# A change to a kernel

A Trainium2 kernel in Tile. Each change is traced through the code before it is run; then its result is given, and at the end why.

## The inputs

From the reference program:

~~~python
D_MODEL = 1024
BATCH = 1
SEQ = 256
DEPTH = 2
GRID_W = 64
CTX_LEN = 256
N_MIXERS = 3
N_POOL_LAYERS = len(range(0, DEPTH, N_MIXERS))
N_DIFF_LAYERS = len(range(1, DEPTH, N_MIXERS))
N_NAT_LAYERS = len(range(2, DEPTH, N_MIXERS))
D_FF = ((8 * D_MODEL // 3 + 255) // 256) * 256
N_MOD = 9
POOL_WINDOWS = (2, 4, 8, 16)
POOL_GROUPS = len(POOL_WINDOWS)
POOL_GW = D_MODEL // POOL_GROUPS
DIFF_HEADS = 8
DIFF_HD = D_MODEL // DIFF_HEADS // 2
NAT_HEADS = 16
NAT_HD = D_MODEL // NAT_HEADS
NAT_WIN_ROWS = 8
NAT_WIN_COLS = 16
ROPE_THETA = 10000.0
Q_BLOCK = 128
NORM_EPS = 1e-6
HEAD_DIM = 64
N_A_LAYERS = DEPTH // 2
N_B_LAYERS = DEPTH - N_A_LAYERS
MEM_LEN = 256
MEM_HEADS = 4
MEM_W = MEM_HEADS * HEAD_DIM
RWKV_HEADS = (D_MODEL - MEM_W) // HEAD_DIM
RWKV_W = RWKV_HEADS * HEAD_DIM
DECAY_LORA = 64
AAA_LORA = 64
GATE_LORA = 128
RWKV_SHIFT_W = 3 * RWKV_W + DECAY_LORA + AAA_LORA + GATE_LORA
A_IN_W = RWKV_SHIFT_W + MEM_W
DIL_GROUP_HEADS = 4
BLOCK = 128
def setup_inputs(seed=0):
    out = dict(first_inputs(seed))
    for name, value in second_inputs(seed + 1).items():
        if name != "x":
            out[name + "_2"] = value
    return out
def setup_inputs(seed=0):
    import zlib
    import numpy as np
    out = dict(_drawn_inputs(seed))
    spreads = {}
    factors = {'ffn_pre_norm_2': 4.526,
     'mix_norm_2': 3.098,
     'ffn_post_norm_2': 5.571,
     'mem_norm_2': 8.0,
     'mem_q_norm_2': 8.0,
     'mem_k_norm_2': 8.0,
     'a_w_up_2': 4.593,
     'a_a0_2': 3.288,
     'a_kk_scale_2': 51.008,
     'a_k_a_2': 5.88,
     'a_lnx_g_2': 26.386,
     'a_lnx_b_2': 53.551,
     'b_q_norm_2': 8.0,
     'kv_norm_2': 8.0,
     'kv_k_norm_2': 8.0,
     'rel_bias_2': 12.093}
    for name, (base, spread) in spreads.items():
        noise = np.random.default_rng([zlib.crc32(name.encode()), seed]).standard_normal(out[name].shape)
        drawn = base * np.exp(spread * noise) if base else spread * noise
        out[name] = __import__('jax').numpy.asarray(drawn.astype(out[name].dtype))
    for name, factor in factors.items():
        out[name] = (out[name] * factor).astype(out[name].dtype)
    return out
~~~

## The kernel

This version passes the check below. Parts that the changes do not touch are left out, as marked.

~~~python
import math
from contextlib import ExitStack
import concourse.bass as bass
import concourse.tile as tile
from concourse import mybir
from concourse._compat import with_exitstack
F32 = mybir.dt.float32
F32R = mybir.dt.float32r
I32 = mybir.dt.int32
U8 = mybir.dt.uint8
AF = mybir.ActivationFunctionType
ALU = mybir.AluOpType
AX = mybir.AxisListType
# ... lines 14 to 16 left out
NC = 8
T = 256
# ... lines 19 to 27 left out
class Core:
# ... lines 29 to 35 left out
        self.rawp, self.whp, self.wlp = self.pool("rawp", 2), self.pool("whp", 3), self.pool("wlp", 3)
# ... lines 37 to 41 left out
    def pool(self, name, bufs, ctx=None, **k):
        return (ctx or self.ctx).enter_context(self.tc.tile_pool(name=name, bufs=bufs, **k))
    def stage(self, name, banks, level=2, **bufs):
# ... lines 45 to 48 left out
        sc = self.scopes[level] = ExitStack()
# ... lines 50 to 68 left out
    def load_first(self):
# ... lines 70 to 72 left out
        self.ident = self.cst.tile([128, 128], F32, name="ident")
        nc.sync.dma_start(out=self.ident, in_=self.a["ident"])
    def page(self, dt=F32, name="pg", n=512, role=None):
        role = role or ("g" if n > 272 else "hp")
        return self.pages[role].tile([128, n], dt, tag=role, name=name)
    def bank(self, name, role="s", n=512):
        pool, tag = self.banks[role]
        return pool.tile([128, n], F32, tag=tag, name=name)
    def mm(self, name):
        return self.bank(name, "m")
    def ms(self, name):
        return self.bank(name, "s")
    def sm(self, shape, name="sm", tag=None):
        return self.smp.tile(shape, F32, tag=tag or name, name=name)
    def wblk(self, src, n):
        nc = self.nc
        raw = self.rawp.tile([128, 2048], F32, tag="raw", name="raw")
        nc.sync.dma_start(out=raw[:, :n], in_=src)
        hi = self.whp.tile([128, 2048], F32R, tag="hi", name="whi")
        lo = self.wlp.tile([128, 2048], F32R, tag="lo", name="wlo")
        h = n // 2
        for s in (slice(0, h), slice(h, n)):
            nc.scalar.copy(out=hi[:, s], in_=raw[:, s])
            nc.vector.tensor_sub(lo[:, s], raw[:, s], hi[:, s].bitcast(F32))
        return hi, lo
    def mac3(self, out, wh, wl, xh, xl, start, stop):
        mmul = self.nc.tensor.matmul
        mmul(out, lhsT=wh, rhs=xh, start=start, stop=False)
        mmul(out, lhsT=wh, rhs=xl, start=False, stop=False)
        mmul(out, lhsT=wl, rhs=xh, start=False, stop=stop)
    def split(self, hi, lo, x):
        self.nc.scalar.copy(out=hi, in_=x)
        self.nc.vector.tensor_sub(lo, x, hi.bitcast(F32))
    def scaled_split(self, hi, lo, x, col):
        self.nc.scalar.mul(out=hi, in_=x, mul=col)
# ... lines 108 to 120 left out
    def stats(self, x, bc=True):
        nc = self.nc
        acc = self.page(name="acc", n=256, role="st")
        for k in range(NC):
            if k == 0:
                nc.scalar.square(out=acc, in_=x[k])
            else:
                q = self.page(name="sq", n=256, role="st")
                nc.scalar.square(out=q, in_=x[k])
                nc.vector.tensor_add(acc, acc, q)
        ps = self.ms("ssp")
        for t in range(2):
            nc.tensor.matmul(ps[:, t:t + 1], lhsT=acc[:, t * 128:(t + 1) * 128], rhs=self.ones[:, 0:1], start=True, stop=True)
        v = self.sm([128, 2], "st_v")
        nc.vector.tensor_scalar(out=v, in0=ps[:, 0:2], scalar1=1.0 / D, scalar2=EPS, op0=ALU.mult, op1=ALU.add)
        r = self.sm([128, 2], "st_r")
        self.rsqrt(r, v, 2)
        if not bc:
            return r, None
        dg = self.page(name="dg", n=256, role="st")
        for t in range(2):
            nc.vector.tensor_scalar(out=dg[:, t * 128:(t + 1) * 128], in0=self.ident, scalar1=r[:, t:t + 1], scalar2=None, op0=ALU.mult)
        pb = self.ms("rbp")
        nc.tensor.matmul(pb[:, 0:T], lhsT=self.ones, rhs=dg, start=True, stop=True)
        rb = self.page(name="rb", n=256, role="st")
        nc.scalar.copy(out=rb, in_=pb[:, 0:T])
        return r, rb
    def modulate(self, s, i, rb, A, B, xh, xl, sl=None):
# ... lines 149 to 160 left out
        for g, ps in ((0, pg), (1, pu)):
# ... lines 162 to 167 left out
        nc.scalar.copy(out=gh[:, sl], in_=sg[:, :n])
        nc.vector.tensor_sub(gl[:, sl], sg[:, :n], gh[:, sl].bitcast(F32))
    def ffn_first(self, s, x, w_in, w_out, gm, streams, post, lead=2, tail=2, fill=(), early=0):
# ... lines 171 to 173 left out
        parts = [slice(c, c + T) for c in streams]
# ... lines 175 to 222 left out
    def ada_setup(self):
# ... lines 224 to 226 left out
        self.sc = self.cst.tile([128, NC, 32], F32, name="sc")
# ... lines 228 to 230 left out
    def ada_steps(self, l, r, pools=()):
# ... lines 232 to 234 left out
        def step(k):
# ... lines 236 to 241 left out
                nc.tensor.matmul(box["ps"][32 * j:32 * j + 32, :], lhsT=self.sc[:, k, :], rhs=raw[:, j * 512:(j + 1) * 512],
                                 start=k == 0, stop=k == NC - 1, tile_position=(0, 32 * j))
            if k == NC - 1:
# ... lines 245 to 247 left out
                pt = self.ms("adt")
# ... lines 249 to 256 left out
    def vec(self, name, i=0, n=1):
        o = VEC[name] + i
        return self.vecs[:, o:o + n]
# ... lines 260 to 297 left out
    def diff_attention(self, s, xh, xl, norm1, wqkv, wo, gate):
# ... lines 299 to 313 left out
        def rope(out, ps):
            x = self.page(name="rx", n=256, role="qt")
            nc.scalar.copy(out=x, in_=ps)
            pr = self.mm("prot")
# ... lines 318 to 322 left out
        def fm(ps, w, e, sl):
            for k in range(NC):
                c = slice(k * 256 + e * 128, k * 256 + e * 128 + 128)
                self.mac3(ps, w[0][:, c], w[1][:, c], xh[k][:, sl], xl[k][:, sl], k == 0, k == NC - 1)
        def tm(ps, w, t):
# ... lines 328 to 332 left out
        for b in range(4):
            q, kt, v = {}, {}, {}
            wk = self.wblk(wqkv[4 + b], 2048)
            wq = self.wblk(wqkv[b], 2048)
# ... lines 337 to 362 left out
            po = self.bank("po", "a")
            l = self.sm([128, 4, 2], "al")
            for e in range(2):
                for t in range(2):
                    n = e * 2 + t
                    mx = self.sm([128, 2], "amx")
                    ex = []
                    for j in range(2):
                        ps = self.bank("psc", "a")
                        pr = slice(64 * j, 64 * j + 64)
# ... lines 373 to 383 left out
                    pt = self.bank("pat", "a")
# ... lines 385 to 406 left out
            pt = self.bank("pot", "a")
# ... lines 408 to 421 left out
    def first_block(self, s, loads):
# ... lines 423 to 444 left out
        def parts():
            return [self.page(F32R, "xh", role="x") for _ in range(NC)], [self.page(F32R, "xl", role="x") for _ in range(NC)]
        def post(i):
            st[i] = self.stats([t[i] for t in s])
        for l in range(2):
# ... lines 450 to 470 left out
            else:
# ... lines 472 to 478 left out
                x = parts()
                self.ffn_first(s, (mod_norm(1, 2, 6, x, "A12"), *x), w_in(1, 1), w_out(1, 1), (1, 8), (0,), post)
        for k in range(NC):
            nc.vector.scalar_tensor_tensor(out=s[k][0], in0=s[k][0], scalar=self.vec("final_g", k), in1=st[0][1], op0=ALU.mult, op1=ALU.mult)
    def gained(self, s, gain, role="x"):
        out = []
        for k in range(NC):
            p = self.page(F32R, "xg", role=role)
            self.scaled_split(p[:, 0:T], p[:, T:2 * T], s[k], gain(k))
            out.append((p[:, 0:T], p[:, T:2 * T]))
        return out
    def fm(self, ps, w, e, x, n=NC, wc=256):
        for k in range(n):
            c = slice(k * wc + e * 128, k * wc + e * 128 + 128)
            self.mac3(ps, w[0][:, c], w[1][:, c], *x[k], k == 0, k == n - 1)
    def tm(self, ps, w, t, x):
        for k in range(NC):
            c = slice(k * 256, k * 256 + 256)
            xt = [q[:, t * 128:t * 128 + 128] for q in x[k]]
            self.mac3(ps, *xt, w[0][:, c], w[1][:, c], k == 0, k == NC - 1)
    def ffn_second(self, s, gain, w_in, w_out, before=None):
        nc = self.nc
        x = self.gained(s, gain)
        rb = self.stats(s)[1]
        g = []
        for j in range(2 * HALF):
            w = self.wblk(w_in[j], 2048)
            pg, pu = self.mm("pg_"), self.bank("pu_", "f")
            self.fm(pg[:, :T], w, 0, x)
            self.fm(pu[:, :T], w, 1, x)
            m, mu = self.page(name="sg", n=256), self.page(name="su", n=256)
            nc.vector.tensor_tensor(out=m, in0=pg[:, :T], in1=rb, op=ALU.mult)
            nc.scalar.activation(out=m, in_=m, func=AF.Silu)
            nc.vector.tensor_tensor(out=mu, in0=pu[:, :T], in1=rb, op=ALU.mult)
            nc.vector.tensor_tensor(out=m, in0=m, in1=mu, op=ALU.mult)
            p = self.page(F32R, "g2")
            g.append((p[:, 0:T], p[:, T:2 * T]))
            self.split(*g[j], m)
        for d in range(NC):
            ps = self.bank("py", "f")
            for half in range(2):
                w = self.wblk(w_out[half * NC + d], HALF * 128)
                for k in range(HALF):
                    c = slice(k * 128, k * 128 + 128)
                    self.mac3(ps[:, :T], w[0][:, c], w[1][:, c], *g[half * HALF + k], half == 0 and k == 0, half == 1 and k == HALF - 1)
            nc.vector.scalar_tensor_tensor(out=s[d], in0=ps[:, :T], scalar=0.5, in1=s[d], op0=ALU.mult, op1=ALU.add)
    def head_kv(self, x, r, w, nb, role, tmp=None, bank="s"):
        nc = self.nc
        ks, vs = [], []
        for b in range(2 * nb):
            wb = w[b] if isinstance(w, list) else self.wblk(w[b], 2048)
            ps = self.mm("pkv")
            for t in range(2):
                self.tm(ps[:, t * T:t * T + T], wb, t, x)
            o = self.page(name="kvv", role=role if b >= nb else tmp)
            for t in range(2):
                nc.scalar.mul(out=o[:, t * T:t * T + T], in_=ps[:, t * T:t * T + T], mul=r[:, t:t + 1])
            if b >= nb:
                vs.append(o)
# ... lines 538 to 540 left out
            ss = self.sm([128, 8], "kss")
            nc.vector.reduce_sum(ss, sq.rearrange("p (h d) -> p h d", d=64), axis=AX.X)
            nc.vector.tensor_scalar(out=ss, in0=ss, scalar1=1.0 / 64, scalar2=EPS, op0=ALU.mult, op1=ALU.add)
            self.rsqrt(ss, ss, 8, "rh")
            nc.vector.tensor_tensor(out=o.rearrange("p (h d) -> p h d", d=64), in0=o.rearrange("p (h d) -> p h d", d=64),
                                    in1=ss.rearrange("p (h o) -> p h o", o=1).to_broadcast([128, 8, 64]), op=ALU.mult)
            pt = self.bank("pkt", bank)
            for e in range(2):
                for t in range(2):
                    nc.tensor.transpose(pt[:, e * T + t * 128:e * T + t * 128 + 128], o[:, t * T + e * 128:t * T + e * 128 + 128], self.ident)
            kt = self.page(name="kvt", role=role)
            nc.scalar.copy(out=kt, in_=pt)
            ks.append(kt)
        return ks, vs
    def query(self, ps, gain, ss, i, role, tmp=None):
        nc = self.nc
        q = self.page(name="qz", n=256, role=role)
        nc.scalar.mul(out=q, in_=ps, mul=gain)
        sq = self.page(name="qs", n=256, role=tmp)
        nc.scalar.square(out=sq, in_=ps)
        for t in range(2):
            nc.tensor.matmul(ss[:, t, 2 * i:2 * i + 2], lhsT=sq[:, t * 128:t * 128 + 128], rhs=self.blk2, start=True, stop=True)
        return q
    def query_scale(self, ss, r, n, name):
        nc = self.nc
        v = self.sm([128, 2, n], name + "v")
        f = v.rearrange("p t n -> p (t n)")
        if r is None:
            nc.vector.tensor_scalar(out=v, in0=ss, scalar1=1.0 / 64, scalar2=EPS, op0=ALU.mult, op1=ALU.add)
            self.rsqrt(f, f, 2 * n, name)
            nc.vector.tensor_scalar(out=f, in0=f, scalar1=0.125, scalar2=None, op0=ALU.mult)
            return v
        rr = self.sm([128, 2], "qrr")
        nc.vector.tensor_tensor(out=rr, in0=r, in1=r, op=ALU.mult)
        for t in range(2):
            nc.vector.tensor_scalar(out=v[:, t, :], in0=ss[:, t, :], scalar1=rr[:, t:t + 1], scalar2=1.0 / 64, op0=ALU.mult, op1=ALU.mult)
        nc.vector.tensor_scalar(out=v, in0=v, scalar1=EPS, scalar2=None, op0=ALU.add)
        self.rsqrt(f, f, 2 * n, name)
# ... lines 579 to 646 stand in the diff
        up = lambda c: lora[c // 4][:, (c % 4) * 128:(c % 4) * 128 + 128]
        wa0 = self.sm([128, 12], "wa0")
        nc.vector.tensor_scalar(out=wa0, in0=self.vec("a_w0", 0, 12), scalar1=0.5, scalar2=None, op0=ALU.mult)
        mu1 = self.sm([128, 20], "mu1")
        nc.vector.tensor_scalar(out=mu1, in0=self.vec("a_shift_mu", 0, 20), scalar1=-1.0, scalar2=1.0, op0=ALU.mult, op1=ALU.add)
        w_in = a["a_w_in"]
        own = lambda name, n: self.pages["bd"].tile([128, n], F32, tag=name, name=name)
        bd = [own(f"bd{t}", 512) for t in "abk"]
        ar = [own(f"ar{z}", 768) for z in range(3)]
        for t in bd:
            nc.gpsimd.memset(t, 0.0)
# ... lines 658 to 672 stand in the diff
        nc.scalar.activation(out=wa[0:64, :], in_=wa[0:64, :], func=AF.Tanh)
        nc.scalar.activation(out=gl, in_=gl, func=AF.Tanh, scale=0.5)
        nc.vector.tensor_scalar(out=gl, in0=gl, scalar1=1.0, scalar2=0.5, op0=ALU.add, op1=ALU.mult)
        raw, y = {}, {}
        def load(q):
            wk = self.wblk(w_in[3 + q], 2048)
            wr = self.wblk(w_in[q], 2048)
            wv = self.wblk(w_in[6 + q], 2048)
            for c in (2 * q, 2 * q + 1):
                raw[c] = shifted(6 + c, wk), shifted(c, wr), shifted(12 + c, wv)
        def pair(c):
            return self.rwkv_pair(c, *raw[c], wa, gl, wa0, up, bd, ar[c % 3], y)
        load(0)
        g = {0: pair(0)}
        next(g[0])
        for c in range(6):
            next(g[c])
            if c % 2 == 0 and c < 4:
                load(c // 2 + 1)
            if c < 5:
                g[c + 1] = pair(c + 1)
# ... lines 694 to 710 stand in the diff
        H = [slice(0, 64), slice(64, 128)]
        E0 = math.exp(-0.5)
        v4 = lambda t: t.rearrange("p (n i) -> p n i", n=4)
        tmp = lambda name, n=256, role="tm": self.page(name=name, n=n, role=role)
        hp = lambda name, role: v4(tmp(name, 256, role))
        wide = lambda name, role: v4(tmp(name, 512, role))
        bc = lambda m, w=64: m.rearrange("p (o i) -> p o i", o=1).to_broadcast([128, 4, w])
        sel = lambda t: (lambda h, n: t[h, n, :])
        tt = nc.vector.tensor_tensor
# ... lines 720 to 723 left out
        nc.scalar.mul(out=kk, in_=k0, mul=self.vec("a_kk_scale", c))
        sq = tmp("ksq")
        nc.scalar.square(out=sq, in_=kk)
        ks = self.ms("ssk")
        for t in range(2):
            mm(ks[:, 2 * t:2 * t + 2], lhsT=sq[:, t * 128:t * 128 + 128], rhs=self.blk2, start=True, stop=True)
        rn = self.sm([128, 4], "krn")
        nc.vector.tensor_scalar(out=rn, in0=ks[:, 0:4], scalar1=1e-24, scalar2=None, op0=ALU.max)
        self.rsqrt(rn, rn, 4, "rk")
        pt = self.ms("rnt")
        for t in range(2):
            nc.tensor.transpose(pt[0:2, t * 128:t * 128 + 128], rn[:, t * 2:t * 2 + 2], self.ident)
        rt = tmp("rnr")
        nc.scalar.copy(out=rt[0:2, :], in_=pt[0:2, 0:T])
        sg = self.page(name="sgm", role="sg")
        for i in range(2):
            pz = self.ms("pz")
            mm(pz[:, 0:T], lhsT=up(c)[H[i], :], rhs=wa[H[i], :], start=True, stop=True)
            nc.scalar.activation(out=sg[:, i * T:i * T + T], in_=pz[:, 0:T], func=AF.Tanh, scale=0.5, bias=wa0[:, 6 * i + c:6 * i + c + 1])
        nc.vector.tensor_scalar(out=sg, in0=sg, scalar1=1.0, scalar2=0.5, op0=ALU.add, op1=ALU.mult)
        cs, aa = sg[:, 0:T], sg[:, T:2 * T]
        nc.vector.tensor_tensor_scan(cs, self.smask, cs, 0.0, ALU.mult, ALU.add)
        P = tmp("P", 260).rearrange("p (n i) -> p n i", n=4)
        nc.scalar.activation(out=P[:, :, 1:65], in_=v4(cs), func=AF.Exp, scale=-E0)
        nc.gpsimd.memset(P[:, :, 0:1], 1.0)
        pinv = hp("pinv", "tm")
        nc.scalar.activation(out=pinv, in_=v4(cs), func=AF.Exp, scale=E0)
        pc = self.sm([128, 4], "pc")
        nc.vector.tensor_copy(pc, P[:, :, 64])
        pb = self.ms("rnb")
        mm(pb[:, 0:T], lhsT=self.hsel[0:2, :], rhs=rt[0:2, :], start=True, stop=True)
        tt(out=kk, in0=kk, in1=pb[:, 0:T], op=ALU.mult)
        al, rh = ar[:, :, 0:64], ar[:, :, 64:128]
        b, k = hp("bb", "tm"), hp("kb", "tm")
# ... lines 758 to 761 left out
        nc.vector.tensor_scalar(out=aa, in0=aa, scalar1=-1.0, scalar2=self.vec("a_k_a", c), op0=ALU.add, op1=ALU.mult)
        stt(out=k0, in0=aa, scalar=1.0, in1=k0, op0=ALU.add, op1=ALU.mult)
        tt(out=k, in0=v4(k0), in1=pinv, op=ALU.mult)
        for t, d in ((al, bdA), (b, bdB), (k, bdK)):
            for i, h in enumerate(H):
                nc.scalar.copy(out=d[h, :, 64 * i:64 * i + 64], in_=t[h])
        def products(name, d):
            ps = self.bank(name, "g", 1024)
            for n in range(4):
                o = (n // 2) * 512 + (n % 2) * 192
                mm(ps[:, o:o + 192], lhsT=d[:, n, :], rhs=ar[:, n, :], start=True, stop=True)
# ... lines 773 to 775 left out
        g4 = lambda i: self.gmask[:, 64 * i:64 * i + 64].rearrange("p (o w i) -> p o w i", o=1, w=1).to_broadcast([128, 2, 2, 64])
        lev = lambda i: self.levels[:, i * 128:i * 128 + 128]
        px = self.bank("pgx", "l")
        for n in range(4):
            mm(px[:, n * 128:n * 128 + 128], lhsT=bdA[:, n, :], rhs=bdB[:, n, :], start=True, stop=True)
        X, TQ, QT = wide("X", "xq"), wide("TQ", "tq"), wide("QT", "xq")
        tt(out=X, in0=v4(px), in1=bc(self.xmask, 128), op=ALU.mult)
        nc.scalar.copy(out=TQ, in_=bc(self.ident, 128))
        nc.scalar.copy(out=QT, in_=bc(self.ident, 128))
        xt, rb, tb = products("pgb", bdB)
        for i, h in enumerate(H):
            nc.vector.copy_predicated(q4(TQ)[h, :, :, 64 * i:64 * i + 64],
                                      lev(0)[h, 64 * i:64 * i + 64].rearrange("p (o w i) -> p o w i", o=1, w=1).to_broadcast([64, 2, 2, 64]), xt[h])
        nc.vector.copy_predicated(QT, bc(lev(6), 128), X)
        n1, bt, m2, n2, kt, vt = (hp(n, "sc") for n in ("n1", "bt", "m2", "n2", "kt", "vt"))
        tt(out=q4(n1), in0=rb, in1=g4(1), op=ALU.mult)
        nc.scalar.copy(out=q4(bt), in_=tb)
# ... lines 793 to 795 left out
        nc.scalar.copy(out=q4(kt), in_=tk)
        pv = self.ms("pgv")
        for n in range(4):
            for h in H:
                mm(pv[h, n * 64:n * 64 + 64], lhsT=v0[h, n * 64:n * 64 + 64], rhs=self.ident[h, h], start=True, stop=True)
        nc.scalar.copy(out=vt, in_=v4(pv[:, 0:T]))
        stt(out=k0, in0=r0, scalar=self.vec("a_r_k", c), in1=k0, op0=ALU.mult, op1=ALU.mult)
        pg = self.ms("pbv")
        mm(pg[:, 0:T], lhsT=self.blk, rhs=k0, start=True, stop=True)
        bv = tmp("bv", 256, "sc")
        tt(out=bv, in0=pg[:, 0:T], in1=v0, op=ALU.mult)
        yield
        for lv in range(1, 6):
            pz = self.bank("pzl", "l")
# ... lines 810 to 824 left out
        pw, py = self.bank("pw", "cw"), self.bank("py", "cy")
# ... lines 826 to 828 left out
        sm = lambda name, n=4: self.sm([128, n], name)
        st = None
        for n in range(4):
# ... lines 832 to 837 left out
            for h in H:
                mm(U(n)[h], lhsT=TT(h, n), rhs=w[h], start=True, stop=True)
            u = self.sm([128, 64], "ru")
            nc.vector.tensor_copy(u, U(n))
            if n < 3:
                for h in H:
                    mm(S(n)[h], lhsT=BT(h, n), rhs=u[h], start=True, stop=False)
                    mm(S(n)[h], lhsT=KT(h, n), rhs=V(h, n), start=False, stop=True)
                ns = self.sm([128, 64], "rs")
                if st is None:
                    nc.vector.tensor_scalar(out=ns, in0=S(n), scalar1=pc[:, n:n + 1], scalar2=None, op0=ALU.mult)
                else:
                    sp = self.sm([128, 64], "rsp")
                    nc.scalar.mul(out=sp, in_=st, mul=pc[:, n:n + 1])
                    stt(out=ns, in0=S(n), scalar=pc[:, n:n + 1], in1=sp, op0=ALU.mult, op1=ALU.add)
            for h in H:
                mm(Y(n)[h], lhsT=N1(h, n), rhs=u[h], start=True, stop=False)
                if st is not None:
                    mm(Y(n)[h], lhsT=R(h, n), rhs=st[h], start=False, stop=False)
                mm(Y(n)[h], lhsT=N2(h, n), rhs=V(h, n), start=False, stop=True)
            nc.scalar.activation(out=yt[:, n], in_=Y(n), func=AF.Identity, accum_out=ysum[:, n:n + 1])
            st = ns
        mean, var = sm("ymn"), sm("yvr")
        nc.vector.tensor_scalar(out=mean, in0=ysum, scalar1=-1.0 / 64, scalar2=None, op0=ALU.mult)
        sq = hp("ysq", "yt")
        for n in range(4):
            nc.scalar.activation(out=sq[:, n], in_=yt[:, n], func=AF.Square, bias=mean[:, n:n + 1], accum_out=var[:, n:n + 1])
        nc.vector.tensor_scalar(out=var, in0=var, scalar1=1.0 / 64, scalar2=LNX_EPS, op0=ALU.mult, op1=ALU.add)
        self.rsqrt(var, var, 4, "rv")
        for n in range(4):
            nc.vector.tensor_scalar(out=yt[:, n], in0=yt[:, n], scalar1=mean[:, n:n + 1], scalar2=var[:, n:n + 1], op0=ALU.add, op1=ALU.mult)
        pf = self.bank("pyf", "cy")
        for n in range(4):
            for h in H:
                mm(pf[h, n * 64:n * 64 + 64], lhsT=yt[h, n, :], rhs=self.ident[h, h], start=True, stop=True)
        mm(pf[:, T:2 * T], lhsT=up(6 + c), rhs=gl, start=True, stop=True)
        o = self.page(name="yo", n=256, role="y")
        nc.scalar.activation(out=o, in_=pf[:, 0:T], func=AF.Identity, scale=self.vec("a_lnx_g", c), bias=self.vec("a_lnx_b", c))
        tt(out=o, in0=o, in1=bv, op=ALU.add)
        tt(out=o, in0=o, in1=pf[:, T:2 * T], op=ALU.mult)
        y[c] = o
    def memory_in(self, l, role="x"):
        nc = self.nc
        ms = [self.page(name="mem") for _ in range(4)]
        for i in range(4):
            nc.sync.dma_start(out=ms[i], in_=self.a["mem"][:, 2 * i:2 * i + 2, :])
        mk = [ms[k // 2][:, (k % 2) * T:(k % 2) * T + T] for k in range(NC)]
        return self.gained(mk, lambda k: self.vec("mem_norm", l * 8 + k), role), self.stats(mk, bc=False)[0]
    def memory_kv(self, l, x, r, tmp=None, bank="s"):
        return self.head_kv(x, r, [self.wblk(self.a["mem_w_kv"][l][b], 2048) for b in range(2)], 1, "mkv", tmp, bank)
    def query_gain(self, q, k, l):
        g = self.sm([128, 1], "qg")
        self.nc.vector.tensor_tensor(out=g, in0=self.vec(q, l), in1=self.vec(k, l), op=ALU.mult)
        return g
    def shared_kv(self, s):
        x = self.gained(s, lambda k: self.vec("kv_norm", k))
        r, _ = self.stats(s, bc=False)
        return self.head_kv(x, r, self.a["kv_w"], 3, "dkv")
    def bias_setup(self):
# ... lines 897 to 899 left out
        rel = self.sm([32, 12], "rel")
# ... lines 901 to 906 left out
        ps = self.ms("pbias")
        nc.tensor.matmul(ps[0:12, 0:384], lhsT=rel, rhs=oh[0:32, 0:384], start=True, stop=True)
        nc.vector.tensor_tensor(out=ok[0:12, 0:L], in0=ps[0:12, 0:L], in1=ok[0:12, 0:L], op=ALU.mult)
        nc.vector.tensor_tensor(out=ok[0:12, 0:L], in0=ok[0:12, 0:L], in1=ng[0:12, 0:L], op=ALU.add)
        self.skew = self.drp.tile([12, 128, L], F32, name="skew")
        nc.sync.dma_start(out=self.skew, in_=ok[0:12, 0:L].rearrange("p (o l) -> p o l", o=1).to_broadcast([12, 128, L]))
    def bias_pages(self):
        flat = self.skew.rearrange("h c l -> (h c l)")
        bt = [self.page(name="bt", n=768, role="bt") for _ in range(4)]
# ... lines 916 to 920 left out
    def dil_mix(self, s, kv, mem, bt, x, r):
        nc, a = self.nc, self.a
        gd = self.query_gain("b_q_norm", "kv_k_norm", 0)
        gm = self.query_gain("mem_q_norm", "mem_k_norm", 1)
        q, sc = {}, {}
        def queries(chunks, gain):
            n = len(chunks)
            v = self.sm([128, 2, 2 * n], f"dqv{chunks[0]}")
            for i, c in enumerate(chunks):
                b, e = divmod(QORDER.index(c), 2)
                ps = self.mm("pbq")
                self.fm(ps[:, :T], wq[b], e, x)
                ss = ps[:, T:T + 4].rearrange("p (t h) -> p t h", t=2)
                q[c] = self.query(ps[:, :T], gain, ss, 0, "q", "qs")
                nc.vector.tensor_copy(v[:, :, 2 * i:2 * i + 2], ss)
            w = self.query_scale(v, r, 2 * n, f"dq{chunks[0]}")
# ... lines 937 to 952 stand in the diff
            for t in range(2):
                n = 128 * (t + 1)
                ps = [self.bank("dps", "d", 1024) for _ in range(2)]
                for g in range(3):
                    for i in range(2):
                        pr = slice(64 * i, 64 * i + 64)
                        nc.tensor.matmul(ps[i][:, g * n:g * n + n], lhsT=q[2 * g + p][pr, t * 128:t * 128 + 128], rhs=kv[0][g][pr, p * T:p * T + n], start=True, stop=True)
                for i in range(2):
                    ex = self.page(name="dx", n=1024, role="dx")
                    for g in range(3):
                        nc.vector.scalar_tensor_tensor(out=ex[:, g * n:g * n + n], in0=ps[i][:, g * n:g * n + n], scalar=sc[2 * g + p][:, t, i:i + 1],
                                                       in1=bt[2 * p + i][:, g * T + T - n:g * T + T], op0=ALU.mult, op1=ALU.add)
                    m1 = self.sm([128, 1], "dm1")
                    nc.vector.reduce_max(m1, ex[:, 0:3 * n], axis=AX.X)
                    nc.vector.tensor_scalar(out=m1, in0=m1, scalar1=-1.0, scalar2=None, op0=ALU.mult)
                    nc.scalar.activation(out=ex[:, 0:3 * n], in_=ex[:, 0:3 * n], func=AF.Exp, bias=m1, accum_out=l[:, 2 * i + t:2 * i + t + 1])
                    et = self.page(name="det", n=1024, role="dt")
                    for c in range(0, 3 * n, 512):
                        e = min(c + 512, 3 * n)
                        pt = self.bank("dpt", "pt")
                        for j in range(c, e, 128):
                            nc.tensor.transpose(pt[:, j - c:j - c + 128], ex[:, j:j + 128], self.ident)
                        nc.scalar.copy(out=et[:, c:e], in_=pt[:, 0:e - c])
                    o = po[:, (2 * i + t) * 64:(2 * i + t) * 64 + 64]
                    for g in (2, 1, 0):
# ... lines 978 to 986 stand in the diff
        dilated(0, y[0])
        queries([1, 3, 5], gd)
        dilated(1, y[1])
        queries([6, 7], gm)
        mkv = self.memory_kv(1, *mem, "kt", "pt")
        wo = [self.wblk(a["b_w_out"][i], 2048) for i in range(2)]
        memory(0, y[2])
        memory(1, y[3])
        for ks in ((0, 1), (2, 3)):
            for d in range(NC):
                w = wo[d // 4]
                ps = self.mm("pwo")
                for k in ks:
# ... lines 1000 to 1009 stand in the diff
            for i in range(2):
                pr = slice(64 * i, 64 * i + 64)
                nc.tensor.matmul(ps[i][:, t * T:t * T + T], lhsT=q[pr, t * 128:t * 128 + 128], rhs=kt[pr, p * T:p * T + T], start=True, stop=True)
        mx = self.sm([128, 4], "mmx")
        for i in range(2):
            nc.vector.reduce_max(mx[:, 2 * i:2 * i + 2], ps[i][:, 0:512].rearrange("p (t k) -> p t k", t=2), axis=AX.X)
# ... lines 1016 to 1036 stand in the diff
            p = [self.page(F32R, "ym", role=role) for _ in range(n)]
            return [(t[:, 0:T], t[:, T:2 * T]) for t in p]
        g = lambda n, l: lambda k: self.vec(n, l * 8 + k)
        pre = lambda l: self.ffn_second(s, g("ffn_pre_norm", l), a["pre_w_in"][l], a["pre_w_out"][l])
        post = lambda l: self.ffn_second(s, g("ffn_post_norm", l), a["post_w_in"][l], a["post_w_out"][l])
        self.stage("2", {}, level=0, x=8, st=5, mkv=2, cs=1, lv=1)
        self.load_consts(2)
        self.stage("ffn3", dict(m=2, s=2, f=4), g=28, hp=6)
# ... lines 1045 to 1052 stand in the diff
        bt = self.bias_pages()
        post(0)
        kv = self.shared_kv(s)
        mem = self.memory_in(1, "mx")
        pre(1)
        x = self.gained(s, lambda k: self.vec("mix_norm", 8 + k))
        r, _ = self.stats(s, bc=False)
        self.stage("mix", dict(d=2, pt=1, po=1), q=8, qs=2, dx=4, dt=2, ao=2, ym=4, kt=2)
        self.dil_mix(s, kv, mem, bt, x, r)
        self.stage("ffn5", dict(s=2, f=4), hp=6, g=24)
        post(1)
VECS = [("norm_g", 48), ("ada_b", 144), ("pool_scale", 8), ("final_g", 8), ("diff_subln_g", 1), ("diff_lam", 4),
        ("ffn_pre_norm", 16), ("mix_norm", 16), ("ffn_post_norm", 16), ("mem_norm", 16), ("kv_norm", 8),
        ("mem_q_norm", 2), ("mem_k_norm", 2), ("b_q_norm", 1), ("kv_k_norm", 1), ("a_shift_mu", 20),
# ... lines 1067 to 1073 left out
def model_kernel(ctx, tc, a, out):
    nc = tc.nc
    with tc.manual_schedule(engines={mybir.EngineType.SP}):
# ... lines 1077 to 1081 left out
        sc = c.pool("sctx", 1, c.scopes[0]).tile([128, NC, T], F32, name="sc")
        s = [(sx[:, k, :], sc[:, k, :]) for k in range(NC)]
        c.first_block(s, [lambda: nc.sync.dma_start(out=sx, in_=a["x"]), lambda: nc.sync.dma_start(out=sc, in_=a["ctx"])])
# ... lines 1085 to 1089 left out
def _layout(i):
    import numpy as np
    def cols(v):
        return np.ascontiguousarray(v.reshape(-1, 128).T)
    def blocks(w, n=256):
        k, m = w.shape
        return np.ascontiguousarray(w.reshape(k // 128, 128, m // n, n).transpose(2, 1, 0, 3).reshape(m // n, 128, -1))
    def pairs(w):
        return np.ascontiguousarray(w.reshape(8, 128, 2, 22, 128).transpose(3, 1, 0, 2, 4).reshape(22, 128, 2048))
    def halves(w):
        return np.ascontiguousarray(w.reshape(2, 11, 128, 8, 128).transpose(0, 3, 2, 1, 4).reshape(16, 128, 1408))
    def fmaj(x):
        return np.ascontiguousarray(x.reshape(256, 8, 128).transpose(2, 1, 0))
    i = {k: np.asarray(v) for k, v in i.items()}
    z64 = np.zeros((64, 4), np.float32)
    dup = lambda v: np.ascontiguousarray(np.concatenate([v, v], axis=-1).reshape(-1, 128).T)
# ... lines 1106 to 1108 left out
    for n in ("ffn_pre_norm", "mix_norm", "ffn_post_norm", "mem_norm", "kv_norm", "a_shift_mu", "a_w0", "a_a0",
              "a_kk_scale", "a_k_a", "a_r_k", "a_lnx_g", "a_lnx_b"):
        v[n] = cols(i[n + "_2"])
    for n in ("mem_q_norm", "mem_k_norm", "b_q_norm", "kv_k_norm"):
        v[n] = dup(i[n + "_2"])
    o = {"vecs": np.ascontiguousarray(np.concatenate([v[n] for n, _ in VECS], axis=1))}
    o["x"], o["ctx"], o["mem"] = fmaj(i["x"]), fmaj(i["ctx"]), fmaj(i["mem_2"])
    o["cc"] = np.ascontiguousarray(np.stack([i["c"].reshape(8, 128), i["c_ctx"].reshape(8, 128)], axis=2).transpose(1, 0, 2))
    o["ada_w"] = np.ascontiguousarray(i["ada_w"])
    o["ffn_w_in"] = np.stack([pairs(w) for w in i["ffn_w_in"].reshape(4, 1024, 5632)])
    o["ffn_w_out"] = np.stack([halves(w) for w in i["ffn_w_out"].reshape(4, 2816, 1024)])
    for n in ("pre", "post"):
        o[n + "_w_in"] = np.stack([pairs(w) for w in i[f"ffn_{n}_w_in_2"]])
        o[n + "_w_out"] = np.stack([halves(w) for w in i[f"ffn_{n}_w_out_2"]])
# ... lines 1123 to 1129 stand in the diff
    o["lora"] = np.ascontiguousarray(np.concatenate([np.concatenate([i["a_w_up_2"][0], i["a_a_up_2"][0]]), i["a_g_up_2"][0]], axis=1))
    o["rel_bias"] = np.ascontiguousarray(i["rel_bias_2"])
    return o
def _constants():
    import numpy as np
    f = np.float32
    o = {}
    c = {}
    o["ident"] = np.eye(128, dtype=f)
    p = np.arange(128)
# ... lines 1140 to 1154 left out
    c["smask"] = np.repeat((t % 64 != 0).astype(f)[None], 128, axis=0)
    s, u = np.arange(64)[:, None], np.arange(64)[None]
    two = lambda m: np.concatenate([m, m]).astype(f)
    c["gmask"] = np.concatenate([two(s < u), two(s <= u)], axis=1)
# ... lines 1159 to 1161 left out
    o["levels"] = np.ascontiguousarray(np.concatenate([m.T for m in low] + low, axis=1).astype(f))
# ... lines 1163 to 1166 left out
    for k, names in CONSTS.items():
        o[f"consts{k}"] = np.ascontiguousarray(np.concatenate([c[n] for n, _ in names], axis=1))
    bands = []
    for w in (2, 4, 8, 16):
        lo, hi = np.clip(t - w // 2, 0, 255), np.clip(t - w // 2 + w - 1, 0, 255)
        m = np.where((t[:, None] >= lo) & (t[:, None] <= hi), f(1) / (hi - lo + 1).astype(f), f(0)) - np.eye(256, dtype=f)
        bands.append(m.reshape(2, 128, 256).transpose(1, 0, 2).reshape(128, 512))
    o["band"] = np.ascontiguousarray(np.concatenate(bands, axis=1).astype(f))
# ... lines 1175 to 1179 left out
    ok = np.stack([(dist >= 0) & (dist % n == 0) & (dist // n <= 128) for n in (1, 4, 16) for _ in range(4)])
# ... lines 1181 to 1183 left out
def kernel(**inputs):
# ... lines 1185 to 1195 left out
    return _np.ascontiguousarray(got.transpose(2, 1, 0).reshape(1, T, D))
~~~

## The check

Each version is built for the chip and then run in the instruction-level simulator with its race detector on. The run must end, and the outputs must be finite and agree with the reference within bounds. A version can fail by a data race, a semaphore race, a deadlock, NaN or inf, wrong values, a read of memory that it has not written, or a refusal by the build. The simulator fills memory that was never written with NaN and refuses most reads of bytes that still belong to an earlier tile. Tile gives a tile its slot at its first write; tiles of one tag take their slots in the order in which the code first writes them, while other ready work may be reordered; a deadlock over slots is found when the kernel is built.

## Change 1, to the kernel above

~~~diff
--- before.py
+++ after.py
@@ -579,68 +579,10 @@
         for t in range(2):
             nc.vector.tensor_scalar(out=v[:, t, :], in0=v[:, t, :], scalar1=r[:, t:t + 1], scalar2=0.125, op0=ALU.mult, op1=ALU.mult)
         return v
-    def attend_out(self, po, l, out, role):
-        nc = self.nc
-        rl = self.sm([128, 8], "rl")
-        nc.vector.reciprocal(rl, l)
-        o = self.page(name="ao", role=role)
-        nc.vector.tensor_tensor(out=o.rearrange("p (h d) -> p h d", d=64), in0=po.rearrange("p (h d) -> p h d", d=64),
-                                in1=rl.rearrange("p (h o) -> p h o", o=1).to_broadcast([128, 8, 64]), op=ALU.mult)
-        pt = self.ms("aot")
-        for e in range(2):
-            for t in range(2):
-                nc.tensor.transpose(pt[:, e * T + t * 128:e * T + t * 128 + 128], o[:, t * T + e * 128:t * T + e * 128 + 128], self.ident)
-        for e in range(2):
-            self.split(*out[e], pt[:, e * T:e * T + T])
-    def mem_attention(self, q, sc, kv, out, role, bank):
-        nc = self.nc
-        kt, v = kv[0][0], kv[1][0]
-        po = self.ms("mpo")
-        l = self.sm([128, 8], "ml")
-        for h in range(4):
-            pr = slice(64 * (h % 2), 64 * (h % 2) + 64)
-            ps = self.bank("mps", bank)
-            for t in range(2):
-                nc.tensor.matmul(ps[:, t * T:t * T + T], lhsT=q[h // 2][pr, t * 128:t * 128 + 128], rhs=kt[pr, (h // 2) * T:(h // 2) * T + T], start=True, stop=True)
-            mx = self.sm([128, 2], "mmx")
-            nc.vector.reduce_max(mx, ps.rearrange("p (t k) -> p t k", t=2), axis=AX.X)
-            nc.vector.scalar_tensor_tensor(out=mx, in0=mx, scalar=-1.0, in1=sc[:, :, h], op0=ALU.mult, op1=ALU.mult)
-            ex = self.page(name="mex", role=role)
-            for t in range(2):
-                nc.scalar.activation(out=ex[:, t * T:t * T + T], in_=ps[:, t * T:t * T + T], func=AF.Exp, bias=mx[:, t:t + 1], scale=sc[:, t, h:h + 1], accum_out=l[:, t * 4 + h:t * 4 + h + 1])
-            pt = self.bank("mpt", bank)
-            for m in range(2):
-                for t in range(2):
-                    nc.tensor.transpose(pt[:, m * T + t * 128:m * T + t * 128 + 128], ex[:, t * T + m * 128:t * T + m * 128 + 128], self.ident)
-            et = self.page(name="met", role=role)
-            nc.scalar.copy(out=et, in_=pt)
-            for t in range(2):
-                o = po[:, (t * 4 + h) * 64:(t * 4 + h) * 64 + 64]
-                for m in range(2):
-                    nc.tensor.matmul(o, lhsT=et[:, m * T + t * 128:m * T + t * 128 + 128], rhs=v[:, m * T + h * 64:m * T + h * 64 + 64], start=m == 0, stop=m == 1)
-        self.attend_out(po, l, out, role)
-    def project_out(self, s, w, y, n):
-        nc = self.nc
-        for b in range(4):
-            wb = self.wblk(w[b], n * 256)
-            for e in range(2):
-                ps = self.mm("pwo")
-                self.fm(ps[:, :T], wb, e, y, n)
-                d = 2 * b + e
-                nc.vector.tensor_tensor(out=s[d], in0=ps[:, :T], in1=s[d], op=ALU.add)
     def rwkv_mix(self, s, kv):
         nc, a = self.nc, self.a
-        def parts(n):
-            p = [self.page(F32R, "ym", role="x") for _ in range(n)]
-            return [(t[:, 0:T], t[:, T:2 * T]) for t in p]
-        rb = self.stats(s)[1]
-        x = []
-        for k in range(NC):
-            h = self.page(name="h", n=256)
-            nc.vector.scalar_tensor_tensor(out=h, in0=s[k], scalar=self.vec("mix_norm", k), in1=rb, op0=ALU.mult, op1=ALU.mult)
-            p = self.page(F32R, "xg", role="x")
-            x.append((p[:, 0:T], p[:, T:2 * T]))
-            self.split(*x[k], h)
+        x = self.gained(s, lambda k: self.vec("mix_norm", k))
+        r, rb = self.stats(s)
         lora = [self.page(name="lora", role="lora") for _ in range(3)]
         for i in range(3):
             nc.sync.dma_start(out=lora[i], in_=a["lora"][:, i * 512:i * 512 + 512])
@@ -658,15 +600,18 @@
         for t in ar:
             nc.gpsimd.tensor_copy(t.rearrange("p (n j) -> p n j", n=4)[:, :, 128:192],
                                   self.eye.rearrange("p (o i) -> p o i", o=1).to_broadcast([128, 4, 64]))
+        lead = ["m", "l", "l", "cw", "cy", "m", "l", "l"]
         def project(c, wb):
-            ps = self.mm("prw")
+            ps = self.bank("prw", lead.pop(0) if lead else "m")
             self.fm(ps[:, :T], wb, c % 2, x)
-            return ps
+            return ps[:, 0:T]
         def shifted(c, wb):
             ps = project(c, wb)
+            p = self.page(name="pr", n=256, role="tm")
+            nc.vector.tensor_tensor(out=p, in0=ps, in1=rb, op=ALU.mult)
             o = self.page(name="pj", n=256, role="pj")
-            nc.scalar.mul(out=o, in_=ps[:, 0:T], mul=mu1[:, c:c + 1])
-            nc.vector.scalar_tensor_tensor(out=o[:, 1:T], in0=ps[:, 0:T - 1], scalar=self.vec("a_shift_mu", c), in1=o[:, 1:T], op0=ALU.mult, op1=ALU.add)
+            nc.scalar.mul(out=o, in_=p, mul=mu1[:, c:c + 1])
+            nc.vector.scalar_tensor_tensor(out=o[:, 1:T], in0=p[:, 0:T - 1], scalar=self.vec("a_shift_mu", c), in1=o[:, 1:T], op0=ALU.mult, op1=ALU.add)
             return o
         wb = self.wblk(w_in[9], 2048)
         wa, gl = shifted(18, wb), shifted(19, wb)
@@ -694,17 +639,32 @@
                 next(g[c + 1])
             next(g[c], None)
         wq = self.wblk(w_in[10], 2048)
+        gain = self.query_gain("mem_q_norm", "mem_k_norm", 0)
         ssq = self.ms("ssq")
         sq3 = ssq[:, 0:8].rearrange("p (t n) -> p t n", t=2)
-        gain = self.query_gain("mem_q_norm", "mem_k_norm", 0)
-        qz = [self.query(project(20 + e, wq)[:, :T], gain, sq3, e, "pj") for e in range(2)]
-        sc = self.query_scale(sq3, None, 4, "mq")
-        ym = parts(2)
-        self.mem_attention(qz, sc, kv, ym, "x", "m")
-        ys = parts(6)
-        for c in range(6):
-            self.split(*ys[c], y[c])
-        return ys + ym
+        qz = [self.query(project(20 + e, wq), gain, sq3, e, "pj") for e in range(2)]
+        sc = self.query_scale(sq3, r, 4, "mq")
+        ys = [self.page(F32R, "ym", role="x") for _ in range(8)]
+        ys = [(t[:, 0:T], t[:, T:2 * T]) for t in ys]
+        for p in range(2):
+            self.mem_pair(p, qz[p], sc[:, :, 2 * p:2 * p + 2], kv, ys[p], "g", "s", "m", ("xq", "z", "tm"))
+        for c in range(4):
+            self.split(*ys[2 + c], y[c])
+        def add(d, w, c0, ks):
+            ps = self.bank("pwo", "l")
+            for i, k in enumerate(ks):
+                c = c0 + i * 256 + (d % 2) * 128
+                self.mac3(ps[:, :T], w[0][:, c:c + 128], w[1][:, c:c + 128], *ys[k], i == 0, k == ks[-1])
+            nc.vector.tensor_tensor(out=s[d], in0=ps[:, :T], in1=s[d], op=ALU.add)
+        for d in range(NC):
+            if d % 2 == 0:
+                w = self.wblk(a["a_w_out_a"][d // 2], 1536)
+            add(d, w, 0, range(6))
+        w = self.wblk(a["a_w_out_b"], 2048)
+        for c in range(4, 6):
+            self.split(*ys[2 + c], y[c])
+        for d in range(NC):
+            add(d, w, d // 2 * 512, range(6, 8))
     def rwkv_pair(self, c, k0, r0, v0, wa, gl, wa0, up, bd, ar, y):
         nc = self.nc
         mm = nc.tensor.matmul
@@ -937,16 +897,6 @@
             for i, c in enumerate(chunks):
                 sc[c] = w[:, :, 2 * i:2 * i + 2]
         wq = [self.wblk(a["b_w_q"][b], 2048) for b in range(4)]
-        def out(p, po, l, y):
-            rl = self.sm([128, 4], "rl")
-            nc.vector.reciprocal(rl, l)
-            o = self.page(name="ao", n=256, role="ao")
-            nc.vector.tensor_tensor(out=o.rearrange("p (t h d) -> p h t d", h=2, d=64), in0=po[:, 0:T].rearrange("p (h t d) -> p h t d", t=2, d=64),
-                                    in1=rl.rearrange("p (h t o) -> p h t o", t=2, o=1).to_broadcast([128, 2, 2, 64]), op=ALU.mult)
-            pt = self.bank("aot", "pt")
-            for t in range(2):
-                nc.tensor.transpose(pt[:, t * 128:t * 128 + 128], o[:, t * 128:t * 128 + 128], self.ident)
-            self.split(*y, pt[:, 0:T])
         def dilated(p, y):
             po = self.bank("dpo", "po")
             l = self.sm([128, 4], "dl")
@@ -978,9 +928,9 @@
                         for m in range(t + 1):
                             nc.tensor.matmul(o, lhsT=et[:, g * n + m * 128:g * n + m * 128 + 128], rhs=kv[1][g][:, m * T + (2 * p + i) * 64:m * T + (2 * p + i) * 64 + 64],
                                              start=m == 0 and g == 2, stop=m == t and g == 0)
-            out(p, po, l, y)
+            self.pair_out(po, l, y, "ao", "pt")
         def memory(p, y):
-            self.mem_pair(p, q[6 + p], sc[6 + p], mkv, ("d", 1024), "pt", "po", ("dx", "dt"), lambda po, l: out(p, po, l, y))
+            self.mem_pair(p, q[6 + p], sc[6 + p], mkv, y, "d", "pt", "po", ("dx", "dt", "ao"), 1024)
         y = [self.page(F32R, "ym", role="ym") for _ in range(4)]
         y = [(t[:, 0:T], t[:, T:2 * T]) for t in y]
         queries([0, 2, 4], gd)
@@ -1000,10 +950,22 @@
                     c = (d // 2 % 2) * 1024 + k * 256 + (d % 2) * 128
                     self.mac3(ps[:, :T], w[0][:, c:c + 128], w[1][:, c:c + 128], *y[k], k == ks[0], k == ks[-1])
                 nc.vector.tensor_tensor(out=s[d], in0=ps[:, :T], in1=s[d], op=ALU.add)
-    def mem_pair(self, p, q, sc, kv, d, pt, po, roles, out):
+    def pair_out(self, po, l, y, role, bank):
+        nc = self.nc
+        rl = self.sm([128, 4], "rl")
+        nc.vector.reciprocal(rl, l)
+        o = self.page(name="ao", n=256, role=role)
+        nc.vector.tensor_tensor(out=o.rearrange("p (t h d) -> p h t d", h=2, d=64), in0=po[:, 0:T].rearrange("p (h t d) -> p h t d", t=2, d=64),
+                                in1=rl.rearrange("p (h t o) -> p h t o", t=2, o=1).to_broadcast([128, 2, 2, 64]), op=ALU.mult)
+        pt = self.bank("aot", bank)
+        for t in range(2):
+            nc.tensor.transpose(pt[:, t * 128:t * 128 + 128], o[:, t * 128:t * 128 + 128], self.ident)
+        self.split(*y, pt[:, 0:T])
+    def mem_pair(self, p, q, sc, kv, y, d, pt, po, roles, n_page=512):
         nc = self.nc
         kt, v = kv[0][0], kv[1][0]
-        ps = [self.bank("mps", *d) for _ in range(2)]
+        ps = self.bank("mps", d, 1024)
+        ps = [ps[:, 0:512], ps[:, 512:1024]]
         po = self.bank("mpo", po)
         l = self.sm([128, 4], "ml")
         for t in range(2):
@@ -1016,21 +978,21 @@
         m3 = mx.rearrange("p (i t) -> p i t", t=2)
         nc.vector.scalar_tensor_tensor(out=m3, in0=m3, scalar=-1.0, in1=sc.rearrange("p t i -> p i t"), op0=ALU.mult, op1=ALU.mult)
         for i in range(2):
-            ex = self.page(name="mex", n=1024, role=roles[0])
+            ex = self.page(name="mex", n=n_page, role=roles[0])
             for t in range(2):
                 n, c = 2 * i + t, slice(t * T, t * T + T)
                 nc.scalar.activation(out=ex[:, c], in_=ps[i][:, c], func=AF.Exp, bias=mx[:, n:n + 1], scale=sc[:, t, i:i + 1], accum_out=l[:, n:n + 1])
             tp = self.bank("mpt", pt)
             for n in range(4):
                 nc.tensor.transpose(tp[:, n * 128:n * 128 + 128], ex[:, n * 128:n * 128 + 128], self.ident)
-            et = self.page(name="met", n=1024, role=roles[1])
+            et = self.page(name="met", n=n_page, role=roles[1])
             nc.scalar.copy(out=et[:, 0:512], in_=tp)
             for t in range(2):
                 for m in range(2):
                     h = 2 * p + i
                     nc.tensor.matmul(po[:, (2 * i + t) * 64:(2 * i + t) * 64 + 64], lhsT=et[:, (2 * t + m) * 128:(2 * t + m) * 128 + 128],
                                      rhs=v[:, m * T + h * 64:m * T + h * 64 + 64], start=m == 0, stop=m == 1)
-        out(po, l)
+        self.pair_out(po, l, y, roles[2], pt)
     def second_block(self, s):
         a = self.a
         def parts(n, role):
@@ -1045,8 +1007,7 @@
         mkv = self.memory_kv(0, *self.memory_in(0))
         pre(0)
         self.stage("rwkv", dict(m=1, s=1, g=1, l=2, cw=1, cy=1), hp=2, y=6, lora=3, yt=3, sg=1, pj=12, tm=10, tq=3, xq=4, z=2, sc=19, bd=1)
-        y = self.rwkv_mix(s, mkv)
-        self.project_out(s, a["a_w_out"], y, 8)
+        self.rwkv_mix(s, mkv)
         self.stage("dil", dict(m=2), level=1, dkv=6, bt=4, mx=8)
         self.stage("ffn4", dict(s=2, f=4), hp=6, g=24)
         self.bias_setup()
@@ -1123,7 +1084,10 @@
     o["pool_w"] = np.ascontiguousarray(i["pool_w"][0].reshape(4, 2, 128, 256).transpose(2, 0, 1, 3).reshape(128, 2048))
     o["diff_w_qkv"], o["diff_w_o"] = blocks(i["diff_w_qkv"][0]), blocks(i["diff_w_o"][0])
     o["mem_w_kv"] = np.stack([blocks(w) for w in i["mem_w_kv_2"]])
-    o["a_w_in"], o["a_w_out"] = blocks(i["a_w_in_2"][0]), blocks(i["a_w_out_2"][0])
+    o["a_w_in"] = blocks(i["a_w_in_2"][0])
+    wa = blocks(i["a_w_out_2"][0]).reshape(4, 128, 8, 256)
+    o["a_w_out_a"] = np.ascontiguousarray(wa[:, :, (6, 7, 0, 1, 2, 3)].reshape(4, 128, 1536))
+    o["a_w_out_b"] = np.ascontiguousarray(wa[:, :, 4:6].transpose(1, 0, 2, 3).reshape(128, 2048))
     wq = i["b_w_q_2"][0].reshape(1024, 8, 128)
     o["b_w_q"], o["kv_w"] = blocks(np.concatenate([wq[:, c] for c in QORDER], axis=1)), blocks(i["kv_w_2"])
     o["b_w_out"] = np.ascontiguousarray(blocks(i["b_w_out_2"][0]).reshape(2, 2, 128, 1024).transpose(0, 2, 1, 3).reshape(2, 128, 2048))
~~~

### Trace

1. Hunks in order.
- a. Removes `attend_out`, `mem_attention`, `project_out`. `rwkv_mix` builds `x` by `gained` (role "x") and keeps `r`, `rb` from `stats`.
- b. `project` takes banks from `lead`; `shifted` adds page `p` (role "tm") = `ps * rb`.
- c. Tail of `rwkv_mix`: `query_scale(sq3, r, ...)`, eight "x" pages, `mem_pair` with banks g, s, m and pages xq, z, tm; output projection on bank "l" in two passes.
- d, e. `dil_mix` uses `pair_out` and the new `mem_pair` signature.
- f. `pair_out` added; `mem_pair` takes one 1024-column PSUM tile for both heads.
- g. Page width becomes `n_page`.
- h. The `project_out` call goes.
- i. Layouts `a_w_out_a`, `a_w_out_b`.

2. Arithmetic of the normalisation. Old: projection of `s * g * rb`. New: projection of `s * g`, then `ps * rb`; `rb` is per token along the free axis, so it commutes with the projection. The shift then reads `p[:, 0:T - 1]`, already scaled per token, so token t-1 carries its own factor. For the queries, `ss` holds unnormalised sums; the `r` branch forms `rsqrt(ss*r*r/64 + EPS) * r * 0.125`, which equals the old scale times the `r` now missing from `q`. `r` is [128, 2], token on partition, the same layout as `ss[:, t, :]`. The algebra agrees.

3. Do `r` and `rb` live long enough? `r` has tag "st_r"; no `stats` call runs inside `rwkv_mix` after the first, so no tile there waits for its slot. `rb` has role "st" (5 slots), which only `stats` allocates in the printed lines. `rb` is written by `nc.scalar.copy(out=rb, ...)` before the first `tensor_tensor` that reads it.

4. The `lead` banks, with m=1, l=2, cw=1, cy=1. Calls: `wa`→m, `gl`→l, then `load(0)`: chunk 6→l, 0→cw, 12→cy, 7→m, 1→l, 13→l. That is eight names for eight projections; later ones use "m". Each tile is released by its one reader, the multiply into `p`, which waits on `rb` (bank "s", not in `lead`) and a "tm" slot. The fifth-to-eighth reuse of m and l waits only on earlier-written multiplies. `pgx`, `pw`, `py` come later in program order. All tiles are [128, 512], as the tags already hold. No cycle forms here.

5. "tm" pressure, 10 slots. Could `load(1)` at c=0 need a "tm" slot held by a suspended pair? Each `p` is read by two instructions right after its write and freed, so one free slot suffices. `load` follows two `next` calls on `g[c]`, and `g[c + 1]` is not yet started. The printed "tm" pages (ksq, rnr, P, pinv, bb, kb) have their printed readers ahead of the printed `yield`. Lines 720 to 723, 758 to 761 and 810 to 828 are left out, so the full live count cannot be formed; the printed ones leave at least four slots.

6. Role "x", 8 slots. `x` takes all eight; its last readers are `project(20)` and `project(21)`, written before any `ys` write. First writes of `ys` run 0, 1 (in `pair_out`), 2 to 5, then 6, 7, and all eight fit once `x` is freed. Pass one reads `ys[0..5]`, each split earlier; `ys[6]`, `ys[7]` are split before pass two.

7. Bank "s" has one slot. `ssq` is written by the `query` matmuls and released after `query_scale` reads `ss[:, t, :]`; `project` uses "m" meanwhile. `mem_pair` then passes `pt="s"`: `tp` for i=0, copied to `et`, released; `tp` for i=1 likewise; `aot` last, released by `split`. Each user depends only on earlier ones.

8. Bank "m" has one slot. `po` for p=0 is first written at the first value matmul, after `prw` of chunk 21 was read by `query`. It is released by the multiply in `pair_out`, which needs `rl` and a "tm" page, neither waiting on m. `po` for p=1 follows. Groups in `po`: columns (2i+t)*64, `start=m == 0`, `stop=m == 1`, one group finished before the next opens. The Trainium skill, PSUM — Partial Sum Buffer, states that a first matmul clears written-bits of the bank, not data, so finished columns 0:64 survive the start at 64:128.

9. The shared score tile. `self.bank("mps", d, 1024)` is 4 KiB per partition, two banks; tags "g" (`products`) and "d" (`dps`) are both 1024 wide already. The matmuls for i=0 and i=1 use partitions 0:64 and 64:128, different row tiles. The same skill page states that different row tiles must not write one bank together. `ps = [ps[:, 0:512], ps[:, 512:1024]]` puts i=0 in the first bank and i=1 in the second: 512 fp32 columns are 2 KiB. Each output `t * T:t * T + T` stays inside its bank. Readers `reduce_max` and `Exp` cover 0:512 of each half, all written by t=0, 1. VectorE and ScalarE on one bank are ordered by data: `Exp` needs `mx`.

10. Pages in the rwkv `mem_pair`. `ex` (xq, 4 slots) and `et` (z, 2 slots) are 512 wide; the four transposes read 0:512 of `ex`, written by two activations. `et[:, 0:512]` is whole. xq already holds 512-wide tiles; the width of z sits in left-out lines, and growth is at most 2 × 1 KiB, while the stage gains no new role. All pairs are complete by then, so the slots are free. In `dil_mix`, `n_page=1024` keeps the old shapes.

11. Small tags. `rl`, `ml` are [128, 4] and `mmx` [128, 4], within the sizes used before. `sc[:, :, 2p:2p+2]` gives [128, t, i]; `sq3` column 2e+i is head i of pair e, which matches `q=qz[p]`. `kt[pr, p*T:...]` and `v[:, m*T + h*64...]` equal the indices of the removed `mem_attention` with h=2p+i. `pair_out` reorders (h t d) to (t h d) and transposes, so `ys[p]` holds features 128p to 128p+127 of the memory output.

12. Output weights. `blocks` gives [4, 128, k*256+col]. `a_w_out_a` orders k as 6, 7, 0, 1, 2, 3, and `ys` is mem0, mem1, y0..y3: they match the old order `ys + ym`. For d=7, i=5: c = 1280+128 = 1408, end 1536, the last loaded column. `wblk` with n=1536 splits halves of 768. `range(6)[-1]` is 5, so the stop falls on the last chunk. `a_w_out_b` is [p, b, kk, 256]: d=0 gives c=0, 256; d=7 gives 1536+128 and 1536+256+128 = 1920, end 2048. k=4, 5 pair with `ys[6]`, `ys[7]` = y4, y5. Both passes add into `s[d]`, one PSUM input each. `hi`/`lo` have 3 slots and each pass needs at most one block at a time.

13. New operands: `tt(out=p, in0=ps, in1=rb)` has one PSUM input and full partitions; `nc.scalar.mul` now reads SBUF. The removed blocks carried no explicit waits; Tile derives them from tile accesses. `parts` in `second_block` remains defined.

14. No fault was found on the printed lines. The riskiest new access is the pair of row-tile matmuls into one `mps` tile, closed by the 512-column split into separate banks. The remaining doubt is slot and space pressure on "tm" and "z" in left-out lines, and rounding from the moved normalisation, which keeps the hi/lo split. The version should pass.

Verdict before the run: it passes the check (chance of passing: 77 in 100).

### Result

The version passed the check.

## Why change 1 passed

A near version deadlocked:

~~~text
DeadlockException: Deadlock detected!
Tile whi_18844 (needed by I-18846, InstTensorCopy from kernel.py::95) is waiting for a slot of tag 'hi' of pool 'whp' (bufs=3); all of that tag's slots are held by whi_18700, whi_18748, whi_18796.
Tile mps_18593 (needed by I-18597, InstMatmult from kernel.py::973) is waiting for a slot of tag 'm' of pool 'mmrwkv' (bufs=1); all of that tag's slots are held by mps_18592.
If the tiles on a line above must be live at the same time, raise bufs= for their tag or give some of them another tag.
  line 1155, in kernel: with tile.TileContext(nc) as tc:
~~~

From that version to this one:

~~~diff
--- before.py
+++ after.py
@@ -648,5 +648,5 @@
         ys = [(t[:, 0:T], t[:, T:2 * T]) for t in ys]
         for p in range(2):
-            self.mem_pair(p, qz[p], sc[:, :, 2 * p:2 * p + 2], kv, ys[p], ("m", 512), "m", ("g", 1024), ("xq", "z", "tm"))
+            self.mem_pair(p, qz[p], sc[:, :, 2 * p:2 * p + 2], kv, ys[p], "g", "s", "m", ("xq", "z", "tm"))
         for c in range(4):
             self.split(*ys[2 + c], y[c])
@@ -931,5 +931,5 @@
             self.pair_out(po, l, y, "ao", "pt")
         def memory(p, y):
-            self.mem_pair(p, q[6 + p], sc[6 + p], mkv, y, ("d", 1024), "pt", ("po", 512), ("dx", "dt", "ao"), 1024)
+            self.mem_pair(p, q[6 + p], sc[6 + p], mkv, y, "d", "pt", "po", ("dx", "dt", "ao"), 1024)
         y = [self.page(F32R, "ym", role="ym") for _ in range(4)]
         y = [(t[:, 0:T], t[:, T:2 * T]) for t in y]
@@ -965,6 +965,7 @@
         nc = self.nc
         kt, v = kv[0][0], kv[1][0]
-        ps = [self.bank("mps", *d) for _ in range(2)]
-        po = self.bank("mpo", *po)
+        ps = self.bank("mps", d, 1024)
+        ps = [ps[:, 0:512], ps[:, 512:1024]]
+        po = self.bank("mpo", po)
         l = self.sm([128, 4], "ml")
         for t in range(2):
~~~

The most fragile place is the PSUM assignment in the rwkv call of `mem_pair`, where roles m, s and g have one slot each (`dict(m=1, s=1, g=1, ...)`). The `Exp` that reads `ps[0]` takes its bias from `mx`, and one `scalar_tensor_tensor(out=m3, in0=m3, ...)` rescales all of `mx` after the `reduce_max` of both heads, so both heads' scores must be live together.

The near version took two tiles of `("m", 512)`. `mps_18592` held the only "m" slot until its readers ran, its `Exp` readers need the rescaled `mx`, and that needs the `reduce_max` of `mps_18593`, which could not be written without a slot. The message names that wait: tag 'm', `bufs=1`. The 'hi' line is likely a consequence: the three held `whi` tiles feed projection matmuls that need `ys[0]`. Tile found this while building, so no program resulted.

The rule comes from the message: tiles of one tag that must be live together need as many slots. This version takes one tile, `ps = self.bank("mps", d, 1024)`, on "g", so both heads occupy one slot; `tp` and `aot` use "s" in turn and `po` has "m" alone.

The slices `0:512` and `512:1024` also put the two row tiles in separate 2 KiB banks, so that they do not write one bank at the same time, which the Trainium skill, PSUM — Partial Sum Buffer, warns against; the simulator pass does not settle that for the chip.

The trace in hindsight. Steps 7 to 9 decided it: each single-slot bank has one live tile at a time, and both score halves sit in one "g" tile. Step 9 examined that tile for bank separation and never asked why two tiles would fail on one slot.

Step 4 miscounts in "fifth-to-eighth reuse of m and l": the fifth projection takes "cy", and the reuses are the sixth to the eighth. Its conclusion stands.

Step 5 ("leave at least four slots") and step 10 (width of z, "All pairs are complete by then") rested on left-out lines. The result settles the doubts of step 14: the build found slots and space for "tm" and "z", and the moved normalisation stays within bounds.

To carry over. When a helper is reused in a stage with different bank roles, count the tiles of each tag that its data dependencies keep live together and compare with that stage's `bufs`. Two tiles cannot share a one-slot tag when a reader of the first depends on a result taken from the second.
